# A change to a kernel

A Trainium2 kernel in raw Bass. Each change is traced through the code before it is run; then its result is given, and at the end why.

## The inputs

From the reference program:

~~~python
D_MODEL = 2048
BATCH = 1
SEQ = 256
DEPTH = 2
CHUNK = 64
Q_BLOCK = 128
N_A = DEPTH // 2
N_B = DEPTH - N_A
CONV_E = D_MODEL
CONV_WIDTH = 31
DIFF_HEADS = 8
DIFF_HEAD_DIM = 128
DIFF_QK = DIFF_HEADS * 2 * DIFF_HEAD_DIM
DIFF_V = DIFF_HEADS * 2 * DIFF_HEAD_DIM
EPS = 1e-6
DEPTH_2 = 1
SB_HEADS = 8
SB_HEAD_DIM = 128
SB_WIDTH = SB_HEADS * SB_HEAD_DIM
MLA_HEADS = 8
MLA_NOPE_DIM = 128
MLA_ROPE_DIM = 64
MLA_QK_DIM = MLA_NOPE_DIM + MLA_ROPE_DIM
MLA_V_DIM = 128
MLA_WIDTH = MLA_HEADS * MLA_V_DIM
Q_LORA_RANK = 512
KV_LORA_RANK = 256
ROPE_THETA = 10000.0
D_MIX = SB_WIDTH + MLA_WIDTH
IN_SPLITS = (SB_WIDTH, SB_WIDTH, SB_WIDTH, SB_WIDTH,
             Q_LORA_RANK, KV_LORA_RANK, MLA_ROPE_DIM, MLA_WIDTH)
D_IN = sum(IN_SPLITS)
_drawn_inputs = setup_inputs
def setup_inputs(seed=0):
    out = dict(first_inputs(seed))
    for name, value in second_inputs(seed + 1).items():
        if name != "x":
            out[name + "_2"] = value
    return out
def setup_inputs(seed=0):
    import zlib
    import numpy as np
    out = dict(_drawn_inputs(seed))
    spreads = {}
    factors = {'a_norm_g': 3.519,
     'a_ln_g': 4.238,
     'a_ln_b': 4.827,
     'kv_norm_g': 4.303,
     'k_norm_g': 5.376,
     'b_norm_g': 4.44,
     'b_q_norm_g': 5.962,
     'b_lambda': 4.225,
     'b_subln_g': 21.717,
     'q_norm_w_2': 30.462,
     'kv_norm_w_2': 19.667,
     'pre_norm_w_2': 2.962,
     'post_norm_w_2': 49.4}
    for name, (base, spread) in spreads.items():
        noise = np.random.default_rng([zlib.crc32(name.encode()), seed]).standard_normal(out[name].shape)
        drawn = base * np.exp(spread * noise) if base else spread * noise
        out[name] = __import__('jax').numpy.asarray(drawn.astype(out[name].dtype))
    for name, factor in factors.items():
        out[name] = (out[name] * factor).astype(out[name].dtype)
    return out
~~~

## The kernel

This version passes the check below. Parts that the changes do not touch are left out, as marked.

~~~python
import math
import numpy as np
import concourse.bass as bass
from concourse import mybir
from contextlib import ExitStack
F32 = mybir.dt.float32
F32R = mybir.dt.float32r
ACT = mybir.ActivationFunctionType
ALU = mybir.AluOpType
AX = mybir.AxisListType
P = 128
SEQ = 256
TT = SEQ // P
D = 2048
KT = D // P
NC = 512
TAPS = 31
PAD = TAPS - 1
EPS = 1e-6
DH = 128
ROT = 64
HEADS = 8
LAM_INIT = 0.8 - 0.6 * math.exp(-0.3 * (2 - 1))
MASKED = -2.0 ** 100
ROPE_THETA = 10000.0
UP = list(range(KT))
CHUNKS = []
for j in range(4):
    CHUNKS += [("a_w_in", j * NC, NC, UP, "A", 0), ("a_w_in", D + j * NC, NC, UP, "A", 0)]
CHUNKS += [("a_w_in", 2 * D + j * NC, NC, UP, "A", 0) for j in range(4)]
CHUNKS += [("a_w_out", j * NC, NC, UP, "B", 0) for j in range(4)]
CHUNKS += [("w_kv", j * NC, NC, UP, "A", 0) for j in range(8)]
CHUNKS += [("b_w_in", j * NC, NC, UP, "B", 0) for j in range(8)]
CHUNKS += [("b_w_out", j * NC, NC, UP, "A", 0) for j in range(4)]
IN2 = dict(sb_q=0, sb_k=1024, sb_v=2048, sb_gate=3072, c_q=4096, c_kv=4608, mla_gate=4928)
CHUNKS += [("w_in_2", IN2["c_q"], 512, UP, "B", 0), ("w_in_2", IN2["c_kv"], 320, UP, "B", 0)]
CHUNKS += [("w_q_up_2", DH, NC, UP[:4], "A", 0)]
CHUNKS += [("w_q_up_2", 4 * j * (DH + ROT), NC, UP[:4], "A", 0) for j in range(2)]
CHUNKS += [("w_kv_up_2", 4 * j * 2 * DH, NC, UP[:2], "A", 4) for j in range(2)]
CHUNKS += [("w_kv_up_2", 4 * j * 2 * DH + DH, NC, UP[:2], "A", 4) for j in range(2)]
for part in ("sb_q", "sb_k", "sb_v", "mla_gate", "sb_gate"):
    CHUNKS += [("w_in_2", IN2[part] + j * NC, NC, UP, "B", 0) for j in range(2)]
CHUNKS += [("w_out_2", j * NC, NC, UP[8:] + UP[:8], "A", 0) for j in range(4)]
C_Z, C_OUT, C_K, C_V, C_Q, C_ZB, C_OUTB = 8, 12, 16, 20, 24, 28, 32
C_CQ, C_CKV, C_QR, C_QN, C_KN, C_VN, C_SBQ, C_SBK, C_SBV, C_MG, C_SG, C_OUT2 = 36, 37, 38, 39, 41, 43, 45, 47, 49, 51, 53, 55
TURNED = set(range(C_QN, C_VN))
BY_HEADS = {C_QR: (DH + ROT, ROT)}
BY_HEADS.update({c: (DH + ROT, DH) for c in range(C_QN, C_KN)})
BY_HEADS.update({c: (2 * DH, DH) for c in range(C_KN, C_SBQ)})
NCH = len(CHUNKS)
SEVEN = [dict(c=C_V + 2, which="A", quads=(0, 2, 4, 6), kept=0), dict(c=C_Q, which="B", quads=(3, 5), kept=1),
         dict(c=C_OUT2 + 1, which="A", quads=(3, 5), kept=2)]
LATE = [dict(c=C_SBQ, which="B", quads=(2, 4, 6), col1=(2, 3), col2=(0, 1), more=(4, 5, 7), turned="qu1"),
        dict(c=C_SBK, which="B", quads=(2, 4, 6), col1=(4, 5), col2=(2, 3), more=(7, 0, 1), turned="sq1"),
        dict(c=C_SBV, which="B", quads=(2, 4, 6), col1=(0, 1), col2=(4, 5), more=(7, 2, 3), turned="sk1")]
RES = [dict(c=C_OUT + 2, which="B", quads=(3, 5))]
RES_PAIRS = max(len(g["quads"]) for g in RES)
LATE_BANKS = {}
for g in LATE:
    LATE_BANKS[g["c"]], LATE_BANKS[g["c"] + 1] = g["col1"], g["col2"]
LATE_SUMS = max(len(g["quads"]) for g in LATE)
LATE_PLAIN = 2 * min(len(g["quads"]) for g in LATE)
SIDE_BY_SIDE = RES + SEVEN[:2] + LATE + SEVEN[2:]
for g in SIDE_BY_SIDE:
    plain = [i for i in range(KT // 2) if i not in g["quads"]]
    order, tiles = [0] * KT, CHUNKS[g["c"]][3]
    for n, i in enumerate([*g["quads"], *plain]):
        order[2 * i:2 * i + 2] = tiles[2 * n:2 * n + 2]
    for c in (g["c"], g["c"] + 1):
        CHUNKS[c] = CHUNKS[c][:3] + (order,) + CHUNKS[c][4:]
IN_SEVEN = {c: n for n, g in enumerate(SEVEN) for c in (g["c"], g["c"] + 1)}
IN_RES = {c: n for n, g in enumerate(RES) for c in (g["c"], g["c"] + 1)}
IN_LATE = {c: n for n, g in enumerate(LATE) for c in (g["c"], g["c"] + 1)}
UNITS = [(c, i) for c in range(NCH) for i in range(len(CHUNKS[c][3]) // 2)]
for first in (C_OUT, C_OUTB):
    n = UNITS.index((first, 0))
    UNITS[n:n + 16] = [(first + c, 2 * g + i) for g in range(4) for c in range(2) for i in range(2)]
for g in SIDE_BY_SIDE:
    n = UNITS.index((g["c"], 0))
    at, to = g["quads"][0], g["quads"][-1] + 1
    UNITS[n:n + 16] = ([(g["c"] + c, i) for c in range(2) for i in range(at)]
                       + [(g["c"] + c, i) for i in range(at, to) for c in range(2)]
                       + [(g["c"] + c, i) for c in range(2) for i in range(to, 8)])
UNITS[0:8] = [(0, 0), (1, 0), (0, 1), (1, 1), (0, 2), (0, 3), (1, 2), (1, 3)]
UNITS[8:16] = [(c, i) for c in range(2) for i in range(4, 8)]
DONE = [max(u for u, (c, _) in enumerate(UNITS) if c == n) + 1 for n in range(NCH)]
JUST_DONE = {u: c for c, u in enumerate(DONE)}
FIRST = [next(u for u, (c, _) in enumerate(UNITS) if c == n) for n in range(NCH)] + [len(UNITS)]
NU = len(UNITS)
for g in SIDE_BY_SIDE:
    g["units"] = [UNITS.index((g["c"], i)) for i in g["quads"]]
SEVEN_AT = {u: n for n, u in enumerate(u for g in SIDE_BY_SIDE for u in g["units"])}
# ... lines 93 to 99 stand in the diff
KEEP_AT = [FIRST[C_V + 2] - 8, FIRST[C_Q] - 1]
LATE_ACTS_AT = [DONE[C_OUTB + 1] + at for at in (4, 5, 6)] + [DONE[C_OUTB + 3] + 5]
LATE_DIFF_AT = [[DONE[C_OUTB + 2] + at for at in (3, 4, 5, 7)], [DONE[C_OUTB + 3] + at for at in (3, 3, 4, 8)]]
HALF_SPLIT = {u + 1 for u in SEVEN_AT}
RAW, RAW_WIDE, PARTS = 4, 6, 3
WIDE_FROM, WIDE_TO = 0, 100
RAW_SLOT = [u % (RAW_WIDE if WIDE_FROM <= u < WIDE_TO else RAW) for u in range(NU)]
LOADS = [2 if c in BY_HEADS else 1 for c, _ in UNITS]
RAW_LOADED = [16 * sum(LOADS[v] for v in range(u + 1) if RAW_SLOT[v] == RAW_SLOT[u]) for u in range(NU)]
RAW_PREV = [max([v for v in range(max(0, u - 8), u) if RAW_SLOT[v] == RAW_SLOT[u]], default=None) for u in range(NU)]
AHEAD = PARTS - 1
LAST = FIRST[NCH - 1]
KEPT = [LAST + s for s in range(4, 8)]
PARTS_WIDE, WIDE_SPLIT = 5, range(15, 105)
PART_SLOT = [u % (PARTS_WIDE if u in WIDE_SPLIT else PARTS) for u in range(NU)]
PART_PREV = [max([v for v in range(max(0, u - 10), u) if PART_SLOT[v] == PART_SLOT[u]], default=None) for u in range(NU)]
SPLIT_AT = [v - AHEAD - min((max(v - WIDE_SPLIT[PARTS - 1], 0) + 1) // 2, PARTS_WIDE - PARTS) * (v in WIDE_SPLIT) for v in range(NU + PARTS_WIDE)]
def splits_at(u):
    if u > LAST:
        return {1: [LAST + 3, LAST + 4], 2: [LAST + 5, LAST + 6], 3: [LAST + 7]}.get(u - LAST, [])
    return [v for v in range(u + AHEAD, u + PARTS_WIDE) if SPLIT_AT[v] == u]
CONV_FROM = [19, 35, 51, 67]
POOL_FROM, POOL_TO = 18, 92
LO_BY_POOL = [POOL_FROM <= u < POOL_TO for u in range(NU)]
LO_READY = [("w_lo_pool" if LO_BY_POOL[u] else "w_lo_ready", LO_BY_POOL[:u + 1].count(LO_BY_POOL[u])) for u in range(NU)]
PAIRS, SUMS, ADDENDS = [6, 6, 6, 7], 5, 3
PAIR_FROM = [sum(PAIRS[:j]) for j in range(5)]
SOLO_TAPS, PAIR_TAPS = [], []
for n in PAIRS:
    paired = [1 + i * (TAPS - 1) // (2 * n) for i in range(2 * n)]
    SOLO_TAPS.append([tap for tap in range(TAPS) if tap not in paired])
    PAIR_TAPS.append(paired)
    assert len(SOLO_TAPS[-1]) + 2 * n == TAPS
CONV_TO = 92
ACT_LEAD, DVE_LEAD, PAIR_LAG = -15, 30, 5
PE_ROOM = {u: 27 + 9 * (u % 16 == 3) + 9 * (u in (40, 56, 72, 88)) for u in range(16, CONV_TO + 4)}
ACT_ELSE = {u: 10 + {0: 12, 4: 10, 8: 12}.get(u % 16, 0) for u in range(16, CONV_TO)}
DVE_ELSE = {u: (0 if LO_BY_POOL[u + AHEAD] else 12) + {0: 12, 9: 12}.get(u % 16, 0) for u in range(16, CONV_TO)}
CONV_OPS = {u: [] for u in range(CONV_FROM[0], CONV_TO)}
PAIRS_AT = {u: [] for u in range(CONV_FROM[0], CONV_TO)}
STATS_AT = []
def plan_convolution():
    act_at = dve_at = pe_at = 0
    made, halves, added, taken = [], 0, 0, [0] * 4
    for u in range(CONV_FROM[0], CONV_TO):
        pe_at += PE_ROOM[u]
        act_at, dve_at = act_at + ACT_ELSE[u], dve_at + DVE_ELSE[u]
        while len(made) < PAIR_FROM[4] and act_at < pe_at + ACT_LEAD:
            j = max(i for i in range(4) if PAIR_FROM[i] <= len(made))
            if u < CONV_FROM[j] or len(made) - added >= SUMS:
                break
            PAIRS_AT[u].append((j, len(made) - PAIR_FROM[j], halves % 2))
            halves += 1
            if halves % 2 == 0:
                made.append(u)
            act_at += 17
        act_at = max(act_at, pe_at - 12)
        while dve_at < pe_at + DVE_LEAD and added + sum(taken) < PAIR_FROM[4] + sum(len(t) for t in SOLO_TAPS):
            j = max(i for i in range(4) if PAIR_FROM[i] <= added)
            if j == len(STATS_AT) and added < len(made) and made[added] + PAIR_LAG <= u and taken[j]:
                CONV_OPS[u] += [(j, "add", added - PAIR_FROM[j], i) for i in (0, 2)]
                dve_at, added = dve_at + 12, added + 1
                continue
            j = len(STATS_AT)
            if u < CONV_FROM[j] or taken[j] == len(SOLO_TAPS[j]) - (added < PAIR_FROM[j + 1]):
                break
            kind = "first" if not taken[j] else "tap" if taken[j] + 1 < len(SOLO_TAPS[j]) else "last"
            CONV_OPS[u] += [(j, kind, SOLO_TAPS[j][taken[j]], k) for k in range(4)]
            dve_at, taken[j] = dve_at + 16, taken[j] + 1
            if taken[j] == len(SOLO_TAPS[j]):
                STATS_AT.append(u + (1 if j == 3 else 4))
        dve_at = max(dve_at, pe_at - 30)
    assert added == PAIR_FROM[4] and [len(t) for t in SOLO_TAPS] == taken, (added, taken)
plan_convolution()
MOMENTS_AT = STATS_AT[3]
# ... lines 175 to 189 left out
HG_AT = {"mg": [FIRST[C_MG + 1] + 5, FIRST[C_SG] + 5], "sg": [FIRST[C_SG + 1] + 5, FIRST[C_OUT2] + 4]}
# ... lines 191 to 215 left out
BY_DVE = set(range(C_SBQ, C_MG)) | set(range(C_OUT, C_V)) | set(range(C_Q, C_ZB)) | set(range(C_OUTB, C_CQ)) | set(range(C_OUT2, NCH))
# ... lines 217 to 246 left out
def hybrid_program(nc, t, out):
    with ExitStack() as ctx:
        def sb(name, shape, dt=F32):
            return ctx.enter_context(nc.sbuf_tensor(name, shape, dt))
        S = {n: ctx.enter_context(nc.semaphore(n)) for n in SEMS}
# ... lines 252 to 256 left out
        hi = {"B": sb("actB_hi", [P, KT, SEQ], F32R)}
        lo = {"B": sb("actB_lo", [P, KT, SEQ], F32R)}
        with nc.sbuf_tensor("room_a", [P, KT * SEQ], F32) as room_a:
            pass
        hi["A"] = sb("actA_hi", [P, KT, SEQ], F32R)
# ... lines 262 to 282 left out
        after = sb("after", [P, P], F32R)
# ... lines 284 to 295 left out
        aux = sb("aux", [P, 14592])
        PS = ctx.enter_context(nc.psum_tensor("PS", [P, 8, NC], F32))
        def view(at, *shape):
            n = int(np.prod(shape))
            a = aux[:, at:at + n]
# ... lines 301 to 316 left out
        H8 = HEADS * SEQ
        qn_t, kn_t, qr_t = view(0, HEADS, SEQ), view(H8, HEADS, SEQ), view(2 * H8, HEADS, SEQ)
        v_mla, sq_t, sk_t = view(3 * H8, TT, HEADS * DH), view(4 * H8, HEADS, SEQ), view(5 * H8, HEADS, SEQ)
        v_sb, kr_t = view(6 * H8, TT, HEADS * DH), view(7 * H8, SEQ)
        yw = view(0, TT, D)
        post_gain = aux[:, 2 * H8:3 * H8]
# ... lines 323 to 349 left out
        def rows_of(room, at, step, n, w):
            return room[:, at:at + n * step].rearrange("p (a b) -> p a b", a=n)[:, :, 0:w]
# ... lines 352 to 356 left out
        def d_v(room, h):
            return room[:, 2 * KT * SEQ:3 * KT * SEQ].rearrange("p (t n) -> p t n", t=TT)[:, :, 256 * h:256 * h + 256]
# ... lines 359 to 361 left out
        def act_hi(which, k):
            return hi[which][:, k, :]
# ... lines 364 to 368 left out
        def split_slot(u):
            w = CHUNKS[UNITS[u][0]][2]
            if u in KEPT:
                m = KEPT.index(u)
                return (hi["B"].rearrange("p k s -> p (k s)")[:, 2 * w * m:2 * w * (m + 1)],
# ... lines 374 to 380 left out
        def seven_acts(n):
            return aux[:, KT * SEQ:KT * SEQ + 512 * n].rearrange("p (k t n) -> p k t n", k=2 * n, t=TT)
        def seven_acts_hi(n):
            return aux_r[:, KT * SEQ:KT * SEQ + 512 * n].rearrange("p (m q n) -> p m q n", m=4, q=n)
        def seven_sums(room, n):
            return room[:, KT * SEQ + 2048:KT * SEQ + 2048 + 512 * n].rearrange("p (m q n) -> p m q n", m=4, q=n)
        def flat_a(part):
            return part["A"].rearrange("p k s -> p (k s)")
        def res_sums(room, at):
            return room[:, at:at + 512 * RES_PAIRS].rearrange("p (m q n) -> p m q n", m=4, q=RES_PAIRS)
        def res_join(i):
            return aux[:, i * NC:(i + 1) * NC]
        def flat_b(part):
            return part["B"].rearrange("p k s -> p (k s)")
# ... lines 395 to 397 left out
        def late_diffs(lo_part):
            at, n = 4 * NC + 512 * LATE_SUMS, (12 - LATE_PLAIN) * P
            return [aux_r[:, 6 * H8 + lo_part * n:6 * H8 + (lo_part + 1) * n],
                    flat_a(lo if lo_part else hi)[:, at:at + 4 * P]]
# ... lines 402 to 412 left out
        def sum_room(n, half, all_r):
            g = BY_PARTS[n]
            if n >= OUT_FROM:
                at = (3, 6)[(n - OUT_FROM) % 2] * H8 + half * 2 * NC
                return (aux_r if all_r else aux)[:, at:at + 2 * NC]
            if n >= LATE_FROM:
                if (n - LATE_FROM) % 2 == 0:
                    return (flat_a(hi) if all_r else room_a)[:, half * 2 * NC:(half + 1) * 2 * NC]
                at = (1 + half) * H8 if g["c"] == C_SBV else 5 * H8 + half * 2 * NC
                return (aux_r if all_r else aux)[:, at:at + 2 * NC]
            if n % 2:
                return (aux_r if all_r else aux)[:, (3 * KT * SEQ + half * 2 * NC):(3 * KT * SEQ + (half + 1) * 2 * NC)]
            if g["c"] in IN_RES:
                return (aux_r if all_r else aux)[:, half * 2 * NC:(half + 1) * 2 * NC]
            if g["c"] >= C_Q:
                room = hi["A"].rearrange("p k s -> p (k s)") if all_r else room_a
                return room[:, half * 2 * NC:(half + 1) * 2 * NC]
            return (aux_r if all_r else aux)[:, 2 * KT * SEQ:3 * KT * SEQ].rearrange("p (t n) -> p t n", t=TT)\
# ... lines 431 to 435 left out
        def sum_pair_hi(n, half):
            if n >= OUT_FROM and (n - OUT_FROM) % 2 == 0:
                return aux_r[:, 5 * H8 + half * 2 * NC:5 * H8 + (half + 1) * 2 * NC]
# ... lines 439 to 443 left out
        def out_sums(room):
            return room[:, 0:512 * OUT_PAIRS].rearrange("p (m q n) -> p m q n", m=4, q=OUT_PAIRS)
        def joined(c, tok):
            if c >= C_OUT2:
                return yw[:, tok, (c - C_OUT2) * NC:(c - C_OUT2 + 1) * NC]
# ... lines 449 to 566 left out
        def _(act):
# ... lines 568 to 579 left out
            def split(u):
# ... lines 581 to 587 left out
                if u in KEPT:
                    chunk_done(act, C_OUT2 + 2)
# ... lines 590 to 678 left out
            for u, (c, s) in enumerate(UNITS):
# ... lines 680 to 735 left out
                if u == LATE_ACTS_AT[3] - 2:
                    act.wait_ge(S["late_acts"], 1)
                    chunk_done(act, C_CQ - 1)
                    nc.scalar.activation(flat_a(hi)[:, 4 * NC:4 * NC + 512 * LATE_SUMS],
                                         aux[:, 5 * H8:5 * H8 + 512 * LATE_SUMS], ACT.Copy)\
                        .then_inc(S["late_acts_hi"], 1)
                for i in range(2):
                    if u == LATE_DIFF_AT[i][2] + 1:
                        act.wait_ge(S["late_diff"], i + 1)
                        part = late_diffs(0)[i]
                        nc.scalar.activation(part, aux[:, 4 * H8:4 * H8 + part.shape[-1]], ACT.Copy)\
                            .then_inc(S["late_diff_hi"], 1)
                for n, m in enumerate(KEEP_PAIRS):
                    if u == KEEP_AT[n] + 3:
                        act.wait_ge(S["sevens_acts"], n + 1)
                        nc.scalar.activation(seven_acts_hi(m), seven_sums(aux, m), ACT.Copy)\
                            .then_inc(S["sevens_acts_hi"], 1)
                for n, g in enumerate(SEVEN):
                    if u == DONE[g["c"] + 1] + 1 and g["c"] < C_Q:
                        act.wait_ge(S["sevens_joined"], joins(g["c"] + 1))
                        for tok in range(TT):
                            at = (g["c"] - C_V) * NC
                            a = vals[:, tok, at:at + 2 * NC]
                            nc.scalar.activation(a, a, ACT.Copy, scale=r_x1[:, tok:tok + 1])\
                                .then_inc(S["chunk_read_act"], 1)
                if u in SQUARES_AT:
                    tok = SQUARES_AT.index(u)
                    if tok == 0:
                        act.wait_ge(S["x_rows_loaded"], 16 * len(ROWS_LOAD_AT))
                        act.wait_ge(S["lo_ready"], LO_NO["x7"] + 1)
                    nc.scalar.activation(conv[:, 8 * tok:8 * tok + 8, :].rearrange("p a b -> p (a b)"),
                                         x_res[:, tok, :], ACT.Square,
                                         accum_out=root["x"]["ss"][:, tok:tok + 1])\
                        .then_inc(S["x_squared"], 1)
                if u == SQUARES_AT[1]:
                    guess("x")
                if u == SQUARES_AT[1] + 1:
                    want(SIGMOID)
                if u == ROPE_AT + 3:
                    want(EXP_LN)
                    act.wait_ge(S["lam_in"], 1)
                    nc.scalar.activation(lam_exps, lam_sums, ACT.Exp).then_inc(S["lam_exp"], 1)
                    act.wait_ge(S["angle_ready"], 1)
                    nc.scalar.activation(rope[:, 2, :, :], rope[:, 0, :, :], ACT.Sin)
                    nc.scalar.activation(rope[:, 3, :, :], rope[:, 0, :, :], ACT.Sin, scale=0.5)\
                        .then_inc(S["sines_ready"], 1)
                    table[0] = None
                done = JUST_DONE.get(u, C_Z)
                if done < C_Z and done % 2 == 0:
                    j = done // 2
                    act.wait_ge(S["x_scale_ready"], 1)
                    if j:
                        act.wait_ge(S["y_ready"], j)
                    evacuate(done, stage_at(0), ACT.Copy, r_x)
                if done < C_Z and done % 2:
                    j = done // 2
                    if j:
                        transposed(act, f"y{j - 1}")
                    ins = evacuate(done, lambda tok: chunk_bank(done, tok), ACT.Sigmoid, r_x, last=False)
                    ins.then_inc(S["sig_ready"], 1)
                if s == 3 and 2 <= c <= C_Z and c % 2 == 0:
                    j = c // 2 - 1
                    copy_pairs(f"y{j}", lambda i: y_pad[:, 4 * j + 2 * i:4 * j + 2 * i + 2, PAD:PAD + SEQ], 1.0)
                if u == MOMENTS_AT - 2:
                    want(EXP_LN)
                if u == MOMENTS_AT:
                    guess("ln")
                    want(SILU)
                if u == MOMENTS_AT + 2:
                    act.wait_ge(S["moments_full"], 1)
                    nc.scalar.activation(moments.rearrange("p a b -> p (a b)"), PS[:, 6, :], ACT.Copy)\
                        .then_inc(S["moments_ready"], 1)
                if u - 1 in NORM_AT:
                    j = NORM_AT.index(u - 1)
                    want(SILU)
                    act.wait_ge(S["normed"], j + 1)
                    for k in range(4 * j, 4 * j + 4):
                        ins = nc.scalar.activation(conv[:, k, :], conv[:, k, :], ACT.Silu,
                                                   scale=gain("a_ln_g", k), bias=gain("a_ln_b", k))
                    ins.then_inc(S["silu_ready"], 1)
                if u in Z_EVAC_AT:
                    j = Z_EVAC_AT.index(u)
                    if j == 0:
                        act.wait_ge(S["y_ready"], 4)
                    if j == 1:
                        transposed(act, "y3")
                    if j == 2:
                        act.wait_ge(S["conv_ready"], 3)
                    evacuate(C_Z + j, z_stage(j), ACT.Silu, r_x)
                if u - 1 in Z_AT:
                    j = Z_AT.index(u - 1)
                    for i in range(2):
                        act.wait_ge(S["t_multiplied"], MUL_NO[f"z{j}"] * 2 + i + 1)
# ... lines 829 to 835 stand in the diff
                        .then_inc(S["out_acts_hi"], 1)
                if u == RES_ACTS_AT[1] + 1:
                    act.wait_ge(S["res_acts"], 1)
                    nc.scalar.activation(res_sums(aux_r, 8704), res_sums(aux, 10752), ACT.Copy)\
                        .then_inc(S["res_acts_hi"], 1)
                if u in W_AT:
                    j = W_AT.index(u)
                    transposed(act, f"w{j}")
                    for i in range(2):
                        ins = nc.scalar.activation(x1_t[:, 4 * j + 2 * i:4 * j + 2 * i + 2, :], bank_pair(i),
                                                   ACT.Copy)
                    ins.then_inc(S["x1_kept"], 1)
                    hi_parts(f"w{j}", "A", 4 * j, "kv_norm_g")
                if u == FIRST[C_K] + 2:
                    act.wait_ge(S["x1_ready"], 4)
                    squares_of_rows("x1", 0)
                if u == FIRST[C_K] + 5:
                    squares_of_rows("x1", 1)
                if u == FIRST[C_K] + 6:
                    guess("x1")
                if s == 4 and C_K <= c < C_V:
                    j = c - C_K
                    act.wait_ge(S["x1_kept"], j + 1)
                    for k in range(4 * j, 4 * j + 4):
                        ins = nc.scalar.activation(act_hi("B", k), x1_t[:, k, :], ACT.Copy,
                                                   scale=gain("b_norm_g", k))
                        if k % 2:
                            ins.then_inc(S["t_hi_ready"], 1)
                if u == KEEP_AT[0] - 1:
                    act.wait_ge(S["lo_ready"], LO_NO["b1"] + 1)
                    for k in range(2 * KEEP_PAIRS[0]):
                        ins = nc.scalar.activation(x1_t[:, k, :], x1_t[:, k, :], ACT.Copy, scale=gain("kv_norm_g", k))
                    ins.then_inc(S["sevens_whole"], 1)
                for m, c0, j, dst, scale in ([("k", C_K, j, k_t, 1.0) for j in range(4)]
                                             + [("q", C_Q, j, q_t, qk_gain) for j in range(4)]):
                    if u == STAGED[m, j][0]:
                        source_done(act, c0 + j)
                        if j >= 2:
                            transposed(act, f"{m}{j - 2}")
                        elif m == "k" and j == 0:
                            transposed(act, "z3")
                            act.wait_ge(S["x1_scale_ready"], 1)
                        elif m == "q":
                            transposed(act, f"k{j + 2}")
                        for tok in range(TT):
                            ins = nc.scalar.activation(stage[:, j % 2, tok, :], chunk_source(c0 + j, tok),
                                                       ACT.Square, scale=r_x1[:, tok:tok + 1])
                        ins.then_inc(S["sumsq_ready"], 1)
                    if u == STAGED[m, j][1]:
                        guess(f"{m}{j}")
                    if u == STAGED[m, j][2]:
                        copy_pairs(f"{m}{j}", lambda i: dst[:, 4 * j + 2 * i:4 * j + 2 * i + 2, :], scale)
                if s == 0 and C_V < c <= C_V + 4 and c - 1 not in IN_SEVEN:
                    j = c - C_V - 1
                    evacuate(c - 1, lambda tok: vals[:, tok, j * NC:(j + 1) * NC], ACT.Copy, r_x1)
                h, b = divmod(u - DIFF_FROM, DIFF_STEP)
                if 0 <= h < HEADS:
                    if b == 1:
                        want(EXP_LN)
                        act.wait_ge(S["d_negmax"], h + 1)
                        for m in range(2):
                            for tok, (f, e) in enumerate(((0, 128), (128, 384))):
                                i = 2 * m + tok
                                ins = nc.scalar.activation(work[:, m, f:e], PS[:, 6 + m, f:e], ACT.Exp,
                                                           bias=neg_max[:, i:i + 1],
                                                           accum_out=sums[:, i:i + 1])
                        ins.then_inc(S["d_exp"], 1)
                h, b = divmod(u - DIFF_FROM + 3, DIFF_STEP)
                if 0 <= h < HEADS and b == 0:
                    if h >= 2:
                        act.wait_ge(S["d_out"], h - 1)
                    nc.scalar.activation(d_v_hi(h), d_v(aux, h), ACT.Copy).then_inc(S["d_v_hi"], 1)
                h, b = divmod(u - DIFF_FROM - DIFF_STEP, DIFF_STEP)
                if 0 <= h < HEADS and b == 0:
                    act.wait_ge(S["on_ready"], h + 1)
                    for tok in range(TT):
                        ins = nc.scalar.activation(o_squares, heads_out[:, h % 4, tok, :],
                                                   ACT.Square, accum_out=root[f"o{h}"]["ss"][:, tok:tok + 1])
# ... lines 914 to 1026 left out
                for m, c0, k0 in (("mg", C_MG, 8), ("sg", C_SG, 0)):
# ... lines 1028 to 1032 left out
                    if u in HG_AT[m]:
                        j = HG_AT[m].index(u)
                        gated = qn_t if m == "mg" else sq_t
                        for i in range(2):
                            act.wait_ge(S["t_multiplied"], MUL_NO[f"{m}{j}"] * 2 + i + 1)
                            nc.scalar.activation(hi["A"][:, k0 + 4 * j + 2 * i:k0 + 4 * j + 2 * i + 2, :],
                                                 gated[:, 4 * j + 2 * i:4 * j + 2 * i + 2, :], ACT.Copy)\
                                .then_inc(S["t_hi_ready"], 1)
                if C_OUT2 <= JUST_DONE.get(u, 0) < NCH - 1:
                    source_done(act, JUST_DONE[u])
                    squares_of_output(JUST_DONE[u], JUST_DONE[u] - C_OUT2)
# ... lines 1044 to 1066 left out
        def _(dve):
# ... lines 1068 to 1117 left out
                n = SEVEN_AT[u]
                dve.wait_ge(S["sums_hi"], 2 * n + half + 1)
                V.tensor_tensor(sum_pair_lo(n, half), sum_pair(n, half),
                                sum_pair_hi(n, half).bitcast(F32), ALU.subtract).then_inc(S["sums_lo"], 1)
            def seven_of_acts(n, step):
                m, which = KEEP_PAIRS[n], "AB"[n]
                a, sums_of = seven_acts(m), seven_sums(aux, m)
                a11, a12, a21, a22 = a[:, 0::2, 0, :], a[:, 1::2, 0, :], a[:, 0::2, 1, :], a[:, 1::2, 1, :]
                s1, s2, s3, s4 = (sums_of[:, i, :, :] for i in range(4))
                if step == 0 and n:
                    V.tensor_tensor(a.rearrange("p k t n -> p k (t n)"), hi[which][:, 0:2 * m, :].bitcast(F32),
                                    lo[which][:, 0:2 * m, :].bitcast(F32), ALU.add).then_inc(S["sevens_whole"], 1)
                if step == 1:
                    dve.wait_ge(S["sevens_whole"], n + 1)
                    link(V.tensor_tensor(s1, a21, a22, ALU.add))
                    V.tensor_tensor(s3, a11, a21, ALU.subtract)
                if step == 2:
                    link(V.tensor_tensor(s2, s1, a11, ALU.subtract))
                    V.tensor_tensor(s4, a12, s2, ALU.subtract).then_inc(S["sevens_acts"], 1)
                if step == 4:
                    dve.wait_ge(S["sevens_acts_hi"], n + 1)
                    V.tensor_tensor(seven_sums(aux_r, m), sums_of, seven_acts_hi(m).bitcast(F32), ALU.subtract)\
                        .then_inc(S["sevens_acts_lo"], 1)
            def join_sevens(n, g, part):
                c11, c12, _, c22 = (joined(g["c"] + half, tok) for tok in range(TT) for half in range(2))
                if part == 0:
                    dve.wait_ge(S["sevens_first"], n + 1)
                    link(V.tensor_tensor(c12, PS[:, 5, :], c11, ALU.add))
                    note(V.tensor_tensor(c22, PS[:, 6, :], c12, ALU.add))
                else:
                    dve.wait_ge(S["dve_chain"], n_chain[0])
                    note(V.tensor_tensor(c22, PS[:, 7, :], c22, ALU.add))
                    note(V.tensor_tensor(c12, PS[:, 7, :], c12, ALU.add))
            def finish_sevens(c):
                chunk_done(dve, c)
                dve.wait_ge(S["dve_chain"], n_chain[0])
                first = c == SEVEN[IN_SEVEN[c]]["c"]
                for tok in range(TT):
                    ins = V.tensor_tensor(joined(c, tok), chunk_bank(c, tok), joined(c + 1 if first and tok else c, tok),
                                          ALU.add)
                ins.then_inc(S["sevens_joined"], 1)
            def res_acts(step):
                a11, a12, a21, a22 = (conv[:, half:2 * RES_PAIRS:2, tok * P:(tok + 1) * P]
                                      for tok in range(TT) for half in range(2))
                sums_of = res_sums(aux, 10752)
                s1, s2, s3, s4 = (sums_of[:, i, :, :] for i in range(4))
                if step == 0:
                    dve.wait_ge(S["units_done"], WIDE_SPLIT[-1] + 1)
                    dve.wait_ge(S["lo_ready"], LO_NO["z1"] + 1)
                    link(V.tensor_tensor(s1, a21, a22, ALU.add))
                    V.tensor_tensor(s3, a11, a21, ALU.subtract)
                if step == 1:
                    link(V.tensor_tensor(s2, s1, a11, ALU.subtract))
                    V.tensor_tensor(s4, a12, s2, ALU.subtract).then_inc(S["res_acts"], 1)
                if step == 2:
                    dve.wait_ge(S["res_acts_hi"], 1)
                    V.tensor_tensor(res_sums(aux_r, 10752), sums_of, res_sums(aux_r, 8704).bitcast(F32), ALU.subtract)\
                        .then_inc(S["res_acts_lo"], 1)
            def res_of(c, tok):
                j = (c - C_OUT) % 4
                return x_res[:, tok, j * NC:(j + 1) * NC]
            def join_res(n, g, part):
                c = g["c"]
                if part == 0:
                    dve.wait_ge(S["res_first"], n + 1)
                    note(V.tensor_tensor(res_of(c, 0), res_join(0), res_of(c, 0), ALU.add))
                    link(V.tensor_tensor(res_join(1), PS[:, 5, :], res_join(0), ALU.add))
                    link(V.tensor_tensor(res_join(2), PS[:, 6, :], res_join(1), ALU.add))
                    note(V.tensor_tensor(res_of(c, 1), res_join(2), res_of(c, 1), ALU.add))
                else:
                    dve.wait_ge(S["dve_chain"], n_chain[0])
                    for tok in range(TT):
                        note(V.tensor_tensor(res_of(c + 1, tok), res_join(1 + tok), res_of(c + 1, tok), ALU.add))
                    dve.wait_ge(S["dve_chain"], n_chain[0])
                    for tok in range(TT):
                        note(V.tensor_tensor(res_of(c + 1, tok), PS[:, 7, :], res_of(c + 1, tok), ALU.add))
            def out_acts(step):
                n = 128 * OUT_PAIRS
                room = aux[:, 3 * H8:3 * H8 + 4 * n]
                a = room.rearrange("p (k t n) -> p k t n", t=TT, n=P)
                a11, a12, a21, a22 = a[:, 0::2, 0, :], a[:, 1::2, 0, :], a[:, 0::2, 1, :], a[:, 1::2, 1, :]
                sums_of = out_sums(aux[:, H8:2 * H8])
                s1, s2, s3, s4 = (sums_of[:, i, :, :] for i in range(4))
                if step == 0:
                    dve.wait_ge(S["lo_ready"], LO_NO["mg1"] + 1)
                    dve.wait_ge(S["m_out"], HEADS)
                    link(V.tensor_tensor(room.rearrange("p (k s) -> p k s", s=SEQ),
                                         hi["A"][:, 8:8 + 2 * OUT_PAIRS, :].bitcast(F32),
                                         lo["A"][:, 8:8 + 2 * OUT_PAIRS, :].bitcast(F32), ALU.add))
                if step == 1:
                    link(V.tensor_tensor(s1, a21, a22, ALU.add))
                    V.tensor_tensor(s3, a11, a21, ALU.subtract)
                if step == 2:
                    link(V.tensor_tensor(s2, s1, a11, ALU.subtract))
                    V.tensor_tensor(s4, a12, s2, ALU.subtract).then_inc(S["out_acts"], 1)
                if step == 3:
                    dve.wait_ge(S["out_acts_hi"], 1)
                    V.tensor_tensor(out_sums(flat_b(lo)), sums_of, out_sums(flat_b(hi)).bitcast(F32), ALU.subtract)\
                        .then_inc(S["out_acts_lo"], 1)
            def late_acts(step):
                n = 128 * LATE_SUMS
                a = aux[:, 4 * H8:4 * H8 + 4 * n].rearrange("p (k t n) -> p k t n", t=TT, n=P)
                a11, a12, a21, a22 = a[:, 0::2, 0, :], a[:, 1::2, 0, :], a[:, 0::2, 1, :], a[:, 1::2, 1, :]
                sums_of = aux[:, 5 * H8:5 * H8 + 4 * n]
                s1, s2, s3, s4 = (sums_of[:, i * n:(i + 1) * n].rearrange("p (q n) -> p q n", n=P) for i in range(4))
                if step == 0:
                    dve.wait_ge(S["lo_ready"], LO_NO["v1"] + 1)
                    dve.wait_ge(S["on_ready"], HEADS)
                    link(V.tensor_tensor(aux[:, 4 * H8:4 * H8 + 4 * n].rearrange("p (k s) -> p k s", s=SEQ),
                                         hi["B"][:, 0:2 * LATE_SUMS, :].bitcast(F32),
                                         lo["B"][:, 0:2 * LATE_SUMS, :].bitcast(F32), ALU.add))
                if step == 1:
                    link(V.tensor_tensor(s1, a21, a22, ALU.add))
                    V.tensor_tensor(s3, a11, a21, ALU.subtract)
                if step == 2:
                    link(V.tensor_tensor(s2, s1, a11, ALU.subtract))
                    V.tensor_tensor(s4, a12, s2, ALU.subtract).then_inc(S["late_acts"], 1)
                if step == 3:
                    dve.wait_ge(S["late_acts_hi"], 1)
                    V.tensor_tensor(flat_a(lo)[:, 4 * NC:4 * NC + 4 * n], sums_of,
                                    flat_a(hi)[:, 4 * NC:4 * NC + 4 * n].bitcast(F32), ALU.subtract)\
                        .then_inc(S["late_acts_lo"], 1)
            def late_differences(i, step):
                k0, k1 = (12, KT) if i else (LATE_PLAIN, 12)
                d, rest = (aux[:, at:at + P * (k1 - k0)].rearrange("p (k n) -> p k n", n=P) for at in (4 * H8, 0))
                if step < 2:
                    part = (lo if step else hi)["B"][:, k0:k1, :].bitcast(F32)
                    dve.wait_ge(S["lo_ready"], LO_NO["v3" if i else "v2"] + 1)
                    link(V.tensor_tensor(rest if step else d, part[:, :, 0:P], part[:, :, P:SEQ], ALU.subtract))
                if step == 2:
                    V.tensor_tensor(d, d, rest, ALU.add).then_inc(S["late_diff"], 1)
                if step == 3:
                    dve.wait_ge(S["late_diff_hi"], i + 1)
                    part, part_hi = (late_diffs(n)[i] for n in (1, 0))
                    V.tensor_tensor(part, aux[:, 4 * H8:4 * H8 + P * (k1 - k0)], part_hi.bitcast(F32), ALU.subtract)\
                        .then_inc(S["late_diff_lo"], 1)
            def join_late(n, g):
                r0, r1 = (r_x2[:, tok:tok + 1] for tok in range(TT))
                j00, j01, j10, j11 = (late_join(g, half, tok) for half in range(2) for tok in range(TT))
                _, second, third = (PS[:, bank, :] for bank in g["more"])
                dve.wait_ge(S["late_first"], n + 1)
                note(V.scalar_tensor_tensor(j10, second, r0, j00, ALU.mult, ALU.add))
                link(V.scalar_tensor_tensor(j01, second, r1, j01, ALU.mult, ALU.add))
                V.scalar_tensor_tensor(j11, third, r1, j01, ALU.mult, ALU.add).then_inc(S["late_joined"], 1)
            def finish_late(g, half):
                r0, r1 = (r_x2[:, tok:tok + 1] for tok in range(TT))
                j00, _, j10, j11 = (late_join(g, i, tok) for i in range(2) for tok in range(TT))
                first, second = (PS[:, bank, :] for bank in g["col2" if half else "col1"])
                chunk_done(dve, g["c"] + (1 if half or g["c"] == C_SBV else 0))
                dve.wait_ge(S["dve_chain"], n_chain[0])
                dve.wait_ge(S["late_joined"], LATE.index(g) + 1)
                if half == 0:
                    V.scalar_tensor_tensor(late_out(g, 0, 0), first, r0, j00, ALU.mult, ALU.add)
                    ins = V.scalar_tensor_tensor(late_out(g, 0, 1), second, r1, j11, ALU.mult, ALU.add)
                else:
                    link(V.scalar_tensor_tensor(j10, second, r0, j10, ALU.mult, ALU.add))
                    V.scalar_tensor_tensor(late_out(g, 1, 0), first, r0, j10, ALU.mult, ALU.add)
                    ins = V.scalar_tensor_tensor(late_out(g, 1, 1), second, r1, j11, ALU.mult, ALU.add)
                ins.then_inc(S["late_done"], 1)
            n_hi = [0]
# ... lines 1278 to 1280 left out
            def lo_parts(which, k0, g, tiles=range(4), done="lo_ready", src=None):
                src = src or (lambda i: bank_pair(i // 2)[:, i % 2, :])
                for i in tiles:
                    if i % 2 == 0 or len(tiles) == 1:
                        hi_bank()
                    ins = V.scalar_tensor_tensor(lo[which][:, k0 + i, :], src(i), g(i),
                                                 hi[which][:, k0 + i, :].bitcast(F32), ALU.mult, ALU.subtract)
                ins.then_inc(S[done], 1)
            def gated_parts(name, src, k_src, which, k0, gate_ready):
# ... lines 1290 to 1294 left out
                for i in range(2):
                    hi_bank()
                    ins = V.tensor_tensor(lo[which][:, k0 + 2 * i:k0 + 2 * i + 2, :],
                                          src[:, k_src + 2 * i:k_src + 2 * i + 2, :],
                                          hi[which][:, k0 + 2 * i:k0 + 2 * i + 2, :].bitcast(F32), ALU.subtract)
# ... lines 1300 to 1359 left out
            V.tensor_scalar(hi["A"][:, 0, :], x_t[:, 0, :], gain("a_norm_g", 0), None, ALU.mult)\
                .then_inc(S["x_first_hi"], 1)
            dve.wait_ge(S["x_first_hi"], 1)
            V.scalar_tensor_tensor(lo["A"][:, 0, :], x_t[:, 0, :], gain("a_norm_g", 0),
                                   hi["A"][:, 0, :].bitcast(F32), ALU.mult, ALU.subtract).then_inc(S["x_first_lo"], 1)
# ... lines 1365 to 1446 left out
            for u, (c, s) in enumerate(UNITS):
# ... lines 1448 to 1528 left out
                for step, at in enumerate(OUT_ACTS_AT):
# ... lines 1530 to 1608 left out
                if u - 1 in Z_AT:
                    j = Z_AT.index(u - 1)
                    for i in range(2):
                        hi_bank()
                        at = slice(4 * j + 2 * i, 4 * j + 2 * i + 2)
                        ins = V.tensor_tensor(lo["B"][:, at, :], conv[:, at, :], hi["B"][:, at, :].bitcast(F32),
# ... lines 1615 to 1634 left out
                if 0 <= h < HEADS and b == 0:
                    dve.wait_ge(S["d_v_hi"], h + 1)
                    V.tensor_tensor(d_v(aux_r, h), d_v(aux, h), d_v_hi(h).bitcast(F32), ALU.subtract)\
# ... lines 1638 to 1707 left out
                if u == LAST + 2:
                    dve.wait_ge(S["y_squared"], 6)
                    sums_of = y_sums[:, :].rearrange("p (t j) -> p t j", t=TT)[:, :, 0:3]
                    link(V.tensor_reduce(partial, sums_of, AX.X, ALU.add))
                    link(V.tensor_scalar(mean_so_far, partial, 1.0 / D, EPS, ALU.mult, ALU.add))
                    V.tensor_scalar(half_mean, mean_so_far, -0.5, None, ALU.mult).then_inc(S["post_partial"], 1)
                for c1 in range(C_OUT2, NCH - 1):
                    if u == DONE[c1] + (1 if c1 in IN_SEVEN else 0):
                        scale_output(nc, S, dve, c1, c1 - C_OUT2, chunk_source, yw, post_gain)
# ... lines 1717 to 1740 left out
        def _(pe):
# ... lines 1742 to 1775 left out
            for c in range(NCH):
                for k in range(KT):
# ... lines 1778 to 1792 left out
                    elif c >= C_OUT2:
# ... lines 1794 to 1796 left out
            def products(u, toks=range(TT)):
# ... lines 1798 to 1824 left out
                for kk in range(2):
                    k = k_first + kts[2 * i + kk]
                    for tok in toks:
                        ah = hi[which][:, k, tok * P:(tok + 1) * P]
# ... lines 1829 to 1839 left out
            def seven_products(u):
# ... lines 1841 to 1850 left out
                def act_parts(kk, tok):
                    k = kts[2 * i + kk]
                    return [part[which][:, k, tok * P:(tok + 1) * P] for part in (hi, lo)]
                def act_sums(m):
                    if g["c"] > C_OUT2:
                        return [out_sums(flat_b(part))[:, m - 1, q, :] for part in (hi, lo)]
                    if res:
                        return [res_sums(aux_r, at)[:, m - 1, q, :] for at in (8704, 10752)]
                    if late:
                        return [late_sums(part)[:, m - 1, q, :] for part in (hi, lo)]
# ... lines 1861 to 1876 left out
                if not second:
# ... lines 1878 to 1885 left out
                    elif opens and g["c"] > C_OUT2:
# ... lines 1887 to 1915 left out
            def turned_products(u):
# ... lines 1917 to 1923 left out
                for kk in range(2):
                    k = k_first + kts[2 * i + kk]
                    first, last = i == 0 and kk == 0, i == len(kts) // 2 - 1 and kk == 1
                    for h in range(4):
                        bank = chunk_bank(c, h // 2)[:, h % 2 * SEQ:(h % 2 + 1) * SEQ]
                        wh_h, wl_h = (part[:, kk, h * DH:(h + 1) * DH] for part in (wh, wl))
                        T.matmul(bank, wh_h, hi[which][:, k, :], start=first and h % 2 == 0, stop=False)
                        T.matmul(bank, wh_h, lo[which][:, k, :], start=False, stop=False)
                        ins = T.matmul(bank, wl_h, hi[which][:, k, :], start=False, stop=last and h % 2 == 1)
                ins.then_inc(S["units_done"], 1)
            def first_products(u):
                c, i = UNITS[u]
                wh, wl = w_view(w_hi, u, NC), w_view(w_lo, u, NC)
                for kk in range(2):
                    k = 2 * i + kk
                    ah = [hi["A"][:, k, tok * P:(tok + 1) * P] for tok in range(TT)]
# ... lines 1940 to 2147 left out
def dve_reads(c):
# ... lines 2149 to 2152 left out
    if c >= C_OUT2:
        return "y_scaled", c - C_OUT2 + 1
# ... lines 2155 to 2194 left out
~~~

## The check

Each version is built for the chip and then run in the instruction-level simulator with its race detector on. The run must end, and the outputs must be finite and agree with the reference within bounds. A version can fail by a data race, a semaphore race, a deadlock, NaN or inf, wrong values, a read of memory that it has not written, or a refusal by the build. The simulator fills memory that was never written with NaN and refuses most reads of bytes that still belong to an earlier tile.

## Change 1, to the kernel above

~~~diff
--- before.py
+++ after.py
@@ -93,7 +93,7 @@
 BY_PARTS = [g for g in SIDE_BY_SIDE for _ in g["quads"]]
 LATE_FROM = BY_PARTS.index(LATE[0])
 OUT_FROM, OUT_PAIRS = BY_PARTS.index(SEVEN[2]), len(SEVEN[2]["quads"])
-OUT_ACTS_AT = [FIRST[C_OUT2] + at for at in (-3, -2, -1, 3)]
+OUT_ACTS_AT = [FIRST[C_OUT2] + at for at in (7, 8, 9, 11)]
 W_AT = [DONE[C_OUT + j] + 2 for j in range(3)] + [max(DONE[C_OUT + 3] + 2, DONE[C_OUT + 2] + 4)]
 RES_ACTS_AT = [FIRST[RES[0]["c"]] - at for at in (6, 5, 2)]
 KEEP_PAIRS = [max(len(g["quads"]) for g in SEVEN if g["kept"] == n) for n in range(2)]
@@ -829,7 +829,7 @@
                         ins = nc.scalar.activation(hi["B"][:, 4 * j + 2 * i:4 * j + 2 * i + 2, :],
                                                    conv[:, 4 * j + 2 * i:4 * j + 2 * i + 2, :], ACT.Copy)
                         ins.then_inc(S["t_hi_ready"], 1)
-                if u == OUT_ACTS_AT[3] - 2:
+                if u == OUT_ACTS_AT[3] - 1:
                     act.wait_ge(S["out_acts"], 1)
                     chunk_done(act, C_OUT2 - 1)
                     nc.scalar.activation(out_sums(flat_b(hi)), out_sums(aux[:, H8:2 * H8]), ACT.Copy)\
~~~

### Trace

1. Hunk 1 moves `OUT_ACTS_AT` from F-3, F-2, F-1, F+3 to F+7, F+8, F+9, F+11, where F = `FIRST[C_OUT2]`. It touches `out_acts` steps 0 to 3: `aux[:, 3*H8:3*H8+4n]`, `out_sums(aux[:, H8:2*H8])`, `hi`/`lo["B"]` columns 0:1024, and semaphores `out_acts`, `out_acts_hi`, `out_acts_lo`. Hunk 2 moves the ScalarE copy from `OUT_ACTS_AT[3] - 2` to `- 1`, thus from F+1 to F+10.

2. Do the sums still arrive before their users? `SEVEN[2]` has c = 56 and quads (3, 5). The pair begins at F+8, with order (56,0..2), (57,0..2), (56,3), (57,3), (56,4), (57,4), (56,5), (57,5) and so on. The first seven-product unit is F+14. VectorE raises `out_acts` at F+9, ScalarE copies at F+10, and VectorE subtracts at F+11 after `wait_ge(S["out_acts_hi"], 1)`. Each wait refers to an earlier loop position, so no cycle is visible. Keeping `- 2` would have placed the copy at F+9, which also follows the producer in the same trip. No deadlock here.

3. Is the destination in B free? The copy writes `flat_b(hi)` 0:1024 after `chunk_done(act, C_OUT2 - 1)`, so the products that used B are finished. The next printed user of those columns is `split_slot` for `KEPT`. LAST = F+24, its first kept unit is F+28, and the split waits `chunk_done(act, C_OUT2 + 2)`. That chunk (57) completes after the seven products. This region closes.

4. Sources in A: step 0 adds `hi["A"]` and `lo["A"]` tiles 8 to 11 after `LO_NO["mg1"] + 1`. Chunks 55 to 58 use A as their activations, so these stay intact at F+7.

5. The scratch: H8 = 8*256 = 2048, `OUT_PAIRS` = 2, n = 256. The room `a` is aux 6144:7168. The sums are aux 2048:3072: s1 2048:2304, s2 2304:2560, s3 2560:2816, s4 2816:3072. What else lives there at F+7 and later? `yw = view(0, TT, D)` spans 0:4096, with token half 1 at 2048:4096. Its block for chunk 55 is `yw[:, 1, 0:512]` = aux 2048:2560, exactly s1 and s2. Its block for chunk 56 is 2560:3072, exactly s3 and s4.

6. When is `yw` for chunk 55 written? `if u == DONE[c1] + (1 if c1 in IN_SEVEN else 0): scale_output(..., yw, post_gain)`. Chunk 55 is not in a seven, and its units are F..F+7, so `DONE` = F+8. The body of `scale_output` is not printed, but it receives `yw` and column index 0, and `dve_reads` calls its signal `y_scaled`. It is issued on VectorE at F+8.

7. VectorE order by hand. At F+7, step 0 fills the room. At F+8, step 1 comes first in the loop body and writes s1 and s3; later in that trip `scale_output` writes `yw[:, 1, 0:512]`, destroying s1. At F+9, step 2 computes s2 = s1 - a11 from scaled output values instead of a21 + a22, and stores s2 at 2304:2560, over half of chunk 55's output for the second token half. In the old plan steps 0 to 2 ended at F-1, ScalarE read at F+1, and step 3 read at F+3, all before F+8.

8. Damage that follows: s4 = a12 - s2 is also wrong, so seven products of chunks 56 and 57 use wrong activation sums. Separately, 256 columns of `yw` keep s2 (or what follows from it) for the final output. No printed line restores either. The values are finite, since both sources are written.

9. Chunk 56 and 57 joins write 2560:3072 only after the seven products, which need `out_acts_lo`; s3 and s4 are therefore read in time.

10. Could a race be reported first? The write by `scale_output` and the read in step 2 share one queue. The Trainium skill (VectorE, on the DRAIN) says a same-engine read after write needs a semaphore, and step 2 prints no wait on `y_scaled`. Waits inside `scale_output` or in the omitted lines between may order them. A second candidate is `sum_room`, 3*H8 for unit F+14, against the room read at F+9; its writer's waits are left out. Both stay possible, not shown.

11. Weighing: the overlap of the sums with live `yw` is reached on every schedule and corrupts the output even with perfect ordering. A race report is the main alternative. The forecast is finite wrong values.

Verdict before the run: it gives wrong values (chance of passing: 4 in 100).

### Result

The version failed with a data race.

~~~text
RaceCondition: Single-core race (core 0)
READ(aux) without proper synchronization with prior op WRITE(aux) which is DVE instruction #1406, but this READ is only synchronized with DVE instructions through #1403.
Prior Instruction I-6468 : DVE TensorTensor wait:S[y_squared]>=2 out=[dt.float32@aux_set+2048:[[14592, 128], [1, 512]]] in=[dt.float32@PS_set+1536:[[4096, 128], [1, 512]], dt.float32@aux_set+4096:[[14592, 128], [1, 512]]] op=AluOpType.mult  update:S[y_scaled]++1
Current Instruction I-6471 : DVE TensorTensor out=[dt.float32@aux_set+2304:[[14592, 128], [1, 256]]] in=[dt.float32@aux_set+2048:[[14592, 128], [1, 256]], dt.float32@aux_set+6144:[[14592, 128], [512, 2], [1, 128]]] op=AluOpType.subtract  update:S[dve_chain]++1
~~~

## Trying a fix

Steps 5 to 7 found it. I-6468 is `scale_output` writing `yw[:, 1, 0:512]` at 2048 (DVE #1406); I-6471 is step 2 reading s1 there and writing s2 at 2304, synchronized only to #1403. The sums can take columns `yw` receives later; step 10's room overlap, possible but not shown, can be avoided with separate columns as well.

~~~diff
--- before.py
+++ after.py
@@ -833,5 +833,5 @@
                     act.wait_ge(S["out_acts"], 1)
                     chunk_done(act, C_OUT2 - 1)
-                    nc.scalar.activation(out_sums(flat_b(hi)), out_sums(aux[:, H8:2 * H8]), ACT.Copy)\
+                    nc.scalar.activation(out_sums(flat_b(hi)), out_sums(aux[:, H8 + 2 * NC:2 * H8]), ACT.Copy)\
                         .then_inc(S["out_acts_hi"], 1)
                 if u == RES_ACTS_AT[1] + 1:
@@ -1194,8 +1194,8 @@
             def out_acts(step):
                 n = 128 * OUT_PAIRS
-                room = aux[:, 3 * H8:3 * H8 + 4 * n]
+                room = aux[:, 2 * NC:2 * NC + 4 * n]
                 a = room.rearrange("p (k t n) -> p k t n", t=TT, n=P)
                 a11, a12, a21, a22 = a[:, 0::2, 0, :], a[:, 1::2, 0, :], a[:, 0::2, 1, :], a[:, 1::2, 1, :]
-                sums_of = out_sums(aux[:, H8:2 * H8])
+                sums_of = out_sums(aux[:, H8 + 2 * NC:2 * H8])
                 s1, s2, s3, s4 = (sums_of[:, i, :, :] for i in range(4))
                 if step == 0:
~~~

The sums take 3072:4096 and the room 1024:2048, the `yw` blocks of chunks 57 and 58. Chunk 57 is joined only after products that need `out_acts_lo`; the `mg1` and `m_out` waits should free both old tenants. The room also leaves `sum_room` at 6144. Left-out views or square scratch could still use these columns between F+7 and F+11, and another late-timing fault may have been hidden. A pass is likelier than not. Chance of passing: 72 in 100.

The patched version passed the check.

The run bears out that the sums no longer share bytes with the `yw` block of chunk 55; the patched version was not run on a chip. The patch cures the fault and adds no wait, so the later `OUT_ACTS_AT` stays whole. It uses columns 1024:2048 of `yw` until F+9, where step 2 last reads the room, and columns 3072:4096 until F+11, where step 3 last reads the sums. No run tested the move of `room` alone, so its need is not proven. That the left-out views keep off these columns was a guess.

## Why change 1 failed

The deciding rule comes from the message and the Trainium skill's VectorE page: queue order on VectorE does not make a read after write safe without a semaphore. A wait alone would not be a repair, since s1 would still be overwritten; with the later `OUT_ACTS_AT` and `scale_output` left at F+8 the bytes have to differ.

A chip would be harmed: s1 is replaced by output values, and s2 lands on half of that `yw` block. This follows from the code (not run on a chip). The earlier kernel kept the same addresses safe because its last read of the sums, at F+3, came before F+8.

The trace in hindsight. Steps 5 to 7 found the true cause, down to the bytes and the trip. Steps 10 and 11 went wrong on how it is met. Step 10 cited the rule that a same-engine read after write needs a semaphore, then left the race as merely possible: "Waits inside `scale_output` or in the omitted lines between may order them". Waits inside `scale_output` that precede its write could not order that write before a later read.

The printed step 2 opens directly with `link(V.tensor_tensor(s2, s1, a11, ALU.subtract))` and no wait on `y_scaled`, whereas steps 0 and 3 print their waits. That absence, with the detector running during simulation and the values compared with the reference, should have ranked the race above wrong values.

The second candidate in step 10, the room at `3*H8` against `sum_room`, was not reported. The patched version moves the room away from that address, so its run does not show whether that candidate was real.

Step 9 is wrong about chunk 57: its blocks of `yw` are 1024:1536 and 3072:3584, and only chunk 56 has 2560:3072.

To carry over. When a step is rescheduled past the first write of a tensor sharing its scratch, compare byte ranges at the new trips. If a VectorE write and a later VectorE read overlap, and no semaphore wait or explicit drain between them covers that write or a later VectorE instruction, forecast the race before any wrong values that the overlap would also cause.
